# A change to a kernel

A Trainium2 kernel in raw Bass. Each change is traced through the code before it is run; then its result is given, and at the end why.

## The inputs

From the reference program:

~~~python
D_MODEL = 1024
BATCH = 1
SEQ = 512
DEPTH = 2
CHUNK = 64
Q_BLOCK = 128
D_FF = 2816
EPS = 1e-6
ROPE_BASE = 10000.0
ROPE_DIM = 32
MLA_HEADS = 8
MLA_Q_RANK = 256
MLA_KV_RANK = 128
MLA_NOPE = 64
MLA_ROPE = ROPE_DIM
MLA_V = 64
GLA_HEADS = 4
GLA_DK = 32
GLA_DV = 64
GLA_GATE_RANK = 16
GLA_TAU = 16.0
RET_HEADS = 4
RET_DK = ROPE_DIM
RET_DV = 64
MLA_WIDTH = MLA_HEADS * MLA_V
GLA_WIDTH = GLA_HEADS * GLA_DV
RET_WIDTH = RET_HEADS * RET_DV
MIX_WIDTH = MLA_WIDTH + GLA_WIDTH + RET_WIDTH
IN_SPLITS = (
    MLA_Q_RANK, MLA_KV_RANK, MLA_ROPE,
    GLA_HEADS * GLA_DK, GLA_HEADS * GLA_DK, GLA_WIDTH,
    GLA_GATE_RANK, GLA_WIDTH,
    RET_HEADS * RET_DK, RET_HEADS * RET_DK, RET_WIDTH,
    RET_WIDTH,
)
D_IN = sum(IN_SPLITS)
kernel_name = "hybrid_mla_gla_retention_macaron"
_drawn_inputs = setup_inputs
def setup_inputs(seed: int = 0) -> dict:
    key = jax.random.key(seed)
    ks = jax.random.split(key, 24)
    f32 = jnp.float32
    nrm = lambda k, shape, fan_in: jax.random.normal(k, shape, f32) * (fan_in ** -0.5)
    gain = lambda k, n: 1.0 + 0.02 * jax.random.normal(k, (DEPTH, n), f32)
    x = jax.random.normal(ks[0], (BATCH, SEQ, D_MODEL), f32)
    offset = jax.random.randint(ks[1], (BATCH, 1), 0, SEQ, dtype=jnp.int32)
    positions = offset + jnp.arange(SEQ, dtype=jnp.int32)[None, :]
    return {
        "x": x,
        "positions": positions,
        "ffn1_pre_g": gain(ks[2], D_MODEL),
        "ffn1_post_g": gain(ks[3], D_MODEL),
        "ffn1_w_gate": nrm(ks[4], (DEPTH, D_MODEL, D_FF), D_MODEL),
        "ffn1_w_up": nrm(ks[5], (DEPTH, D_MODEL, D_FF), D_MODEL),
        "ffn1_w_down": nrm(ks[6], (DEPTH, D_FF, D_MODEL), D_FF),
        "mix_pre_g": gain(ks[7], D_MODEL),
        "mix_post_g": gain(ks[8], D_MODEL),
        "w_in": nrm(ks[9], (DEPTH, D_MODEL, D_IN), D_MODEL),
        "mla_q_norm_g": gain(ks[10], MLA_Q_RANK),
        "mla_w_q_up": nrm(ks[11], (DEPTH, MLA_Q_RANK, MLA_HEADS * (MLA_NOPE + MLA_ROPE)), MLA_Q_RANK),
        "mla_kv_norm_g": gain(ks[12], MLA_KV_RANK),
        "mla_w_kv_up": nrm(ks[13], (DEPTH, MLA_KV_RANK, MLA_HEADS * (MLA_NOPE + MLA_V)), MLA_KV_RANK),
        "gla_w_gate_up": nrm(ks[14], (DEPTH, GLA_GATE_RANK, GLA_HEADS * GLA_DK), GLA_GATE_RANK),
        "gla_b_gate": 0.1 * jax.random.normal(ks[15], (DEPTH, GLA_HEADS * GLA_DK), f32),
        "gla_norm_g": gain(ks[16], GLA_DV),
        "ret_norm_g": gain(ks[17], RET_DV),
        "w_out": nrm(ks[18], (DEPTH, MIX_WIDTH, D_MODEL), MIX_WIDTH),
        "ffn2_pre_g": gain(ks[19], D_MODEL),
        "ffn2_post_g": gain(ks[20], D_MODEL),
        "ffn2_w_gate": nrm(ks[21], (DEPTH, D_MODEL, D_FF), D_MODEL),
        "ffn2_w_up": nrm(ks[22], (DEPTH, D_MODEL, D_FF), D_MODEL),
        "ffn2_w_down": nrm(ks[23], (DEPTH, D_FF, D_MODEL), D_FF),
    }
def setup_inputs(seed=0):
    import zlib
    import numpy as np
    out = dict(_drawn_inputs(seed))
    spreads = {}
    factors = {'mla_q_norm_g': 8.0,
     'mla_kv_norm_g': 7.035,
     'gla_norm_g': 14.664,
     'ret_norm_g': 15.744,
     'ffn2_pre_g': 3.818,
     'ffn2_post_g': 5.538}
    for name, (base, spread) in spreads.items():
        noise = np.random.default_rng([zlib.crc32(name.encode()), seed]).standard_normal(out[name].shape)
        drawn = base * np.exp(spread * noise) if base else spread * noise
        out[name] = __import__('jax').numpy.asarray(drawn.astype(out[name].dtype))
    for name, factor in factors.items():
        out[name] = (out[name] * factor).astype(out[name].dtype)
    return out
~~~

## The kernel

This version passes the check below. Parts that the changes do not touch are left out, as marked.

~~~python
from contextlib import ExitStack
import concourse.bass as bass
from concourse import mybir
ALU = mybir.AluOpType
ACT = mybir.ActivationFunctionType
F32 = mybir.dt.float32
F32R = mybir.dt.float32r
I32 = mybir.dt.int32
AX_X = mybir.AxisListType.X
P = 128
SEQ = 512
D = 1024
DT = D // P
# ... lines 14 to 16 left out
CHUNK = 64
NCHUNK = SEQ // CHUNK
BLK = SEQ // P
EPS = 1e-6
TAU = 16.0
HEADS = 8
NOPE, ROPE, DV = 64, 32, 64
QK = NOPE + ROPE
QR, KVR = 256, 128
GH, DK = 4, 32
GV = GH * DV
# ... lines 28 to 30 left out
IN_PAIRS, OUT_PAIRS = 8, 4
MIX_PAIRS = IN_PAIRS + OUT_PAIRS
PAIRS = 2 * FFN_PAIRS + MIX_PAIRS
SLAB = 8 * P
# ... lines 35 to 45 left out
C_QDEC = C_LOW + CHUNK
# ... lines 47 to 62 left out
QK_BANK, LIN_BANKS, OUT_BANK = 0, (1, 6), 7
RING = (2, 3, 4, 5)
STEPS = HEADS * BLK
AHEAD = 3
# ... lines 67 to 73 stand in the diff
    with ctx:
        def sb(name, shape, dt=F32, stack=ctx):
            return stack.enter_context(nc.sbuf_tensor(name, shape, dt))
        per_layer, ahead = {}, {}
        def sem(name, times, before=0):
            made = ctx.enter_context(nc.semaphore(name))
            per_layer[made], ahead[made] = times, before
            return made
        def counter(layer):
            def due(semaphore, n):
                return layer * per_layer[semaphore] + n + ahead[semaphore]
            return due
        ps = ctx.enter_context(nc.psum_tensor("ps", [P, 8, 512], F32))
        x = sb("x", [P, DT, SEQ])
        with ExitStack() as linear:
# ... lines 89 to 91 left out
            qx = sb("qx", [P, 3, 2, GH, P], F32, linear)
        s_gla, s_ret = states[:, 0], states[:, 1]
        xH = sb("xH", [P, DT, SEQ], F32R)
        xL = sb("xL", [P, DT, SEQ], F32R)
        raw = sb("raw", [P, 2, 2 * SLAB])
        WH = sb("WH", [P, 2, 2 * SLAB], F32R)
        WL = sb("WL", [P, 2, 2 * SLAB], F32R)
        rstd_x = sb("rstd_x", [P, SEQ])
# ... lines 100 to 106 left out
        ident = sb("ident", [P, P])
# ... lines 108 to 114 left out
        minus_half = sb("minus_half", [P, 32])
        rx_col = sb("rx_col", [P, BLK])
# ... lines 117 to 124 stand in the diff
        mq = sb("mq", [P, 2, SEQ])
        ckv = sb("ckv", [P, SEQ])
        krgg = sb("krgg", [P, SEQ])
        heads = sb("heads", [P, 4, SEQ])
        gq, gk, rq, rk = (heads[:, t, :] for t in range(4))
# ... lines 130 to 133 left out
        wq = sb("wq", [P, 2, HEADS * P])
# ... lines 135 to 139 left out
        eb = sb("eb", [P, SEQ])
        enb = sb("enb", [P, SEQ])
# ... lines 142 to 144 left out
        kt_gla = sb("kt_gla", [P, BLK, P])
        kt_ret = sb("kt_ret", [P, BLK, P])
# ... lines 147 to 150 left out
        v_mla = sb("v_mla", [P, BLK, HEADS * DV])
        prob = sb("prob", [P, 3, SEQ])
        probT = sb("probT", [P, 2, SEQ])
        tri = const[:, C_TRI:C_TRI + P]
        rot = const[:, C_ROT:C_ROT + P]
        decay = const[:, C_DEC:C_DEC + GH * P].rearrange("p (h i) -> p h i", h=GH)
        low = const[:, C_LOW:C_LOW + CHUNK].bitcast(I32)
        q_dec = const[:, C_QDEC:C_QDEC + CHUNK]
        k_dec = const[:, C_KDEC:C_KDEC + CHUNK]
        chunk_dec = const[:, C_CDEC:C_CDEC + 1]
        sign = const[:, C_SIGN:C_SIGN + 1]
# ... lines 162 to 167 stand in the diff
        pair_done = sem("pair_done", PAIRS, 2)
        gains_landed = sem("gains_landed", 0)
# ... lines 170 to 195 left out
        dve_step = sem("dve_step", DVE_STEPS)
# ... lines 197 to 201 left out
        in_kept = sem("in_kept", 12)
# ... lines 203 to 214 left out
        exp_ready = sem("exp_ready", 3)
# ... lines 216 to 223 left out
        cleared = sem("cleared", 1)
        qg_ready = sem("qg_ready", BLK)
# ... lines 226 to 231 left out
        gr_used = sem("gr_used", BLK)
# ... lines 233 to 238 left out
        headsH_ready = sem("headsH_ready", HEADS // 2)
        headsL_ready = sem("headsL_ready", HEADS // 2)
        vm_psum = sem("vm_psum", BLK)
        vm_kept = sem("vm_kept", BLK)
        q_psum = sem("q_psum", HEADS)
        q_kept = sem("q_kept", HEADS)
        q_ready = sem("q_ready", HEADS)
        k_psum = sem("k_psum", HEADS)
        k_kept = sem("k_kept", HEADS)
        kpe_psum = sem("kpe_psum", 1)
        kpe_copied = sem("kpe_copied", 2)
# ... lines 250 to 259 stand in the diff
            sp.dma_start(raw[:, 0, :], stream[0]).then_inc(landed[0], 16)
            sp.dma_start(gains_all[:], gains_in.rearrange("l p g -> p l g")).then_inc(gains_landed, 16)
            for c in range(4):
                sp.dma_start(x[:, 2 * c:2 * c + 2, :], x_in[:, 2 * c:2 * c + 2, :]).then_inc(x_landed[c], 16)
            sp.dma_start(raw[:, 1, :], stream[1]).then_inc(landed[1], 16)
            sp.dma_start(ident[:], consts[:, C_ID:C_ID + P]).then_inc(ident_landed, 16)
# ... lines 266 to 268 left out
            with sp.Fori(1, DEPTH * PAIRS // 2) as m:
                for slot in range(2):
                    sp.wait_ge(wH_ready, 2 * m + (slot - 1))
                    sp.wait_ge(wL_ready, 2 * m + (slot - 1))
                    sp.dma_start(raw[:, slot, :], stream[2 * m + slot]).then_inc(landed[slot], 16)
            sp.wait_ge(wH_ready, DEPTH * PAIRS - 1)
            sp.wait_ge(wL_ready, DEPTH * PAIRS - 1)
            sp.dma_start(raw[:, 0, :], stream[0]).then_inc(landed[0], 16)
# ... lines 277 to 281 left out
        def _(pe):
            mm = nc.tensor.matmul
# ... lines 284 to 292 left out
            with pe.Fori(0, DEPTH) as layer:
                due = counter(layer)
                def first_pair(p, slot, banks, stage):
                    pe.wait_ge(wH_ready, due(wH_ready, p + 1))
                    pe.wait_ge(wL_ready, due(wL_ready, p + 1))
# ... lines 298 to 394 left out
                def mixer(base, norm):
# ... lines 396 to 399 left out
                    def values_pair(i, banks):
# ... lines 401 to 403 left out
                        for b in range(BLK):
                            dst = ps[:, banks[b // 2], (b % 2) * GV:(b % 2 + 1) * GV]
                            for k in range(DT):
                                at, tok = k * GV, slice(b * P, (b + 1) * P)
# ... lines 408 to 417 left out
                    pe.wait_ge(in_kept, due(in_kept, 4))
# ... lines 419 to 427 left out
                    for c in range(BLK):
                        tok = slice(c * P, (c + 1) * P)
# ... lines 430 to 433 left out
                    pe.wait_ge(in_kept, due(in_kept, 6))
# ... lines 435 to 439 left out
                    pe.wait_ge(in_kept, due(in_kept, 8))
# ... lines 441 to 443 left out
                    for c in range(BLK):
                        tok = slice(c * P, (c + 1) * P)
# ... lines 446 to 448 left out
                    mm(ps[:, 5, :], rot, rq[:], start=True, stop=True).then_inc(rot_ready, 1)
                    pe.wait_ge(exp_ready, due(exp_ready, 3))
                    mm(ps[:, 7, :], rot, rk[:], start=True, stop=True).then_inc(rot_ready, 1)
                    pair(7, (2, 3))
                    pe.wait_ge(in_kept, due(in_kept, 10))
                    mm(ps[0:QK, 1, :], rot[NOPE:QK, 0:QK], krgg[NOPE:QK, :], start=True, stop=True).then_inc(rot_ready, 1)
                    pe.wait_ge(k_ready, due(k_ready, 3))
                    pe.wait_ge(latent_ready, due(latent_ready, 3))
                    for b in range(BLK):
                        last = nc.tensor.transpose(ps[:, 6, b * P:(b + 1) * P], zg[:, b * P:(b + 1) * P], ident[:])
                    last.then_inc(kt_psum, 1)
                    pe.wait_ge(ret_ready, due(ret_ready, 1))
                    for b in range(BLK):
                        last = nc.tensor.transpose(ps[:, 7, b * P:(b + 1) * P], ks_ret[:, b * P:(b + 1) * P], ident[:])
                    last.then_inc(kt_psum, 1)
                    def make_values(b):
                        mm(ps[:, RING[b], :], ckv[:, b * P:(b + 1) * P],
                           wkv[:].rearrange("p (h c) -> p h c", h=HEADS)[:, :, NOPE:NOPE + DV],
                           start=True, stop=True).then_inc(vm_psum, 1)
# ... lines 468 to 473 stand in the diff
                        last.then_inc(q_psum, 1)
                    def make_k(h):
                        pe.wait_ge(q_kept, due(q_kept, h + 1))
                        pe.wait_ge(q_ready, due(q_ready, h + 1))
                        at = h * (NOPE + DV)
                        mm(ps[0:NOPE, QK_BANK, :], wkv[:, at:at + NOPE], ckv[:], start=True, stop=True).then_inc(k_psum, 1)
                    def state_parts(b):
                        if b:
                            pe.wait_ge(state_ready, due(state_ready, b))
                        for c in range(2 if b < BLK - 1 else 1):
                            rows = slice(c * CHUNK, (c + 1) * CHUNK)
# ... lines 485 to 488 left out
                    def gated_scores(b):
                        tok = slice(b * P, (b + 1) * P)
                        pe.wait_ge(qg_ready, due(qg_ready, b + 1))
# ... lines 492 to 499 left out
                    def retention_scores(b):
                        tok = slice(b * P, (b + 1) * P)
# ... lines 502 to 505 left out
                    def linear_values(b):
                        pe.wait_ge(gr_ready, due(gr_ready, b + 1))
                        for kind, (attn, state) in enumerate(((attn_g, s_gla), (attn_r, s_ret))):
                            for h in range(GH):
                                rows = slice(DV * (h % 2), DV * (h % 2 + 1))
# ... lines 511 to 522 left out
                        last.then_inc(gr_used, 1)
# ... lines 524 to 540 left out
                    def linear(n):
# ... lines 542 to 546 left out
                        elif NORM_STEP < n <= NORM_STEP + 2:
                            for t in range(2):
                                linear_squares(2 * (n - NORM_STEP - 1) + t)
                        elif GATE_STEP <= n < GATE_STEP + 4:
                            linear_spread(n - GATE_STEP)
                    def scores(m):
                        h, b = divmod(m, BLK)
                        if b == 0:
                            pe.wait_ge(q_ready, due(q_ready, h + 1))
                            pe.wait_ge(k_kept, due(k_kept, h + 1))
                        if m < BLK:
                            pe.wait_ge(vm_kept, due(vm_kept, m + 1))
# ... lines 559 to 565 stand in the diff
                        last.then_inc(turned, 1)
# ... lines 567 to 581 stand in the diff
                    make_q(0)
                    pe.wait_ge(kpe_ready, due(kpe_ready, 1))
                    mm(ps[NOPE:P, LIN_BANKS[0], :], twice[NOPE:QK, :], krgg[NOPE:QK, :], start=True,
# ... lines 585 to 593 left out
                    for n in range(STEPS):
# ... lines 595 to 597 left out
                            values(n - 1)
                        if h + 2 < HEADS and b == 1:
# ... lines 600 to 617 stand in the diff
                    last.then_inc(pair_done, 1)
                    for i in range(1, OUT_PAIRS):
                        down_pair(base + IN_PAIRS + i, (slot + i) % 2, mixed(i), False, i == OUT_PAIRS - 1)
# ... lines 621 to 625 left out
        def _(act):
            af = nc.scalar.activation
            steps = [0]
            act.wait_ge(landed[0], 16)
            af(WH[:, 0, :], raw[:, 0, :], ACT.Copy).then_inc(wH_ready, 1)
            act.wait_ge(first_gains_ready, 1)
            act.wait_ge(x_ready, 1)
            af(xH[:, 0, :], x[:, 0, :], ACT.Copy, scale=first_gains[:, 0:1]).then_inc(xH_ready, 1)
            with act.Fori(0, DEPTH) as layer:
                due = counter(layer)
                steps[0] = 0
                def link(instruction):
                    steps[0] += 1
                    instruction.then_inc(act_step, 1)
                    act.wait_ge(act_step, due(act_step, steps[0]))
                def high(p, m, slot):
                    act.wait_ge(landed[slot], due(landed[slot], 16 * (m + 1)))
                    act.wait_ge(pair_done, due(pair_done, p - 1))
                    af(WH[:, slot, :], raw[:, slot, :], ACT.Copy).then_inc(wH_ready, 1)
# ... lines 645 to 661 left out
                def square(n, used, src):
                    if n >= 2:
                        act.wait_ge(sq_used, due(sq_used, used + n - 1))
                    af(sq[:, n % 2, :], src, ACT.Square).then_inc(sq_ready, 1)
                def keep_spread(stage, norm):
                    act.wait_ge(spread_ready, due(spread_ready, norm + 1))
                    af(rstd_x[:], ps[:, 6, :], ACT.Copy).then_inc(spread_kept, 1)
# ... lines 669 to 705 left out
                def mixer(base, norm):
# ... lines 707 to 721 left out
                    act.wait_ge(in_kept, due(in_kept, 3))
                    act.wait_ge(mean_ready, due(mean_ready, norm + 1))
                    for j in range(2):
                        af(sq[:, j, :], mq[:, j, :], ACT.Square).then_inc(latent_sq, 1)
                    af(acc[:], ckv[:], ACT.Square).then_inc(latent_sq, 1)
# ... lines 727 to 740 left out
                    af(kf[:], kf[:], ACT.Ln, bias=1.0).then_inc(soft_ready, 1)
# ... lines 742 to 744 left out
                    af(eb[:], ps[:, 7, :], ACT.Exp).then_inc(exp_ready, 1)
                    af(enb[:], ps[:, 7, :], ACT.Exp, scale=-1.0).then_inc(exp_ready, 1)
                    for n in range(NCHUNK):
                        tok = slice(n * CHUNK, (n + 1) * CHUNK)
                        last = af(zg[:, tok], ps[:, 7, tok], ACT.Exp, bias=b_last[:, n:n + 1], scale=-1.0)
                    last.then_inc(exp_ready, 1)
                    high_at(base + 7)
                    for t in range(4):
                        act.wait_ge(in_kept, due(in_kept, 9 + t))
                        af(gates[t][:], gates[t][:], ACT.Silu).then_inc(gate_silu, 1)
                    high_at(base + 8)
                    act.wait_ge(kt_psum, due(kt_psum, 1))
                    af(kt_gla[:].rearrange("p b f -> p (b f)"), ps[:, 6, :], ACT.Copy).then_inc(kt_kept, 1)
                    act.wait_ge(kt_psum, due(kt_psum, 2))
                    af(kt_ret[:].rearrange("p b f -> p (b f)"), ps[:, 7, :], ACT.Copy).then_inc(kt_kept, 1)
                    def keep_q(h):
# ... lines 761 to 763 left out
                        af(qT[0:NOPE, h % 2, :], ps[0:NOPE, QK_BANK, :], ACT.Copy).then_inc(q_kept, 1)
                    def keep_k(h):
                        act.wait_ge(k_psum, due(k_psum, h + 1))
                        af(kT[0:NOPE, h % 2, :], ps[0:NOPE, QK_BANK, :], ACT.Copy).then_inc(k_kept, 1)
                    def exps(m):
                        width = (m % BLK + 1) * P
                        act.wait_ge(top_ready, due(top_ready, m + 1))
                        if m >= 3:
# ... lines 772 to 787 stand in the diff
                            if part == 0:
                                act.wait_ge(gated_scored, due(gated_scored, b + 1))
                                if b >= 1:
                                    act.wait_ge(gr_used, due(gr_used, b))
                                up_scores = ps[:, LIN_BANKS[1], :].rearrange("p (h i) -> p h i", h=GH)
                                for c in range(2):
                                    r = slice(c * CHUNK, (c + 1) * CHUNK)
                                    last = af(attn_g[r, :, r], up_scores[r, :, r], ACT.Copy)
                                last.then_inc(up_kept, 1)
                            elif part == 2:
                                act.wait_ge(gr_used, due(gr_used, b + 1))
                                af(heads[:, :, b * P:(b + 1) * P],
                                   ps[:, LIN_BANKS[1], :].rearrange("p (t i) -> p t i", t=4), ACT.Copy).then_inc(o_kept, 1)
                        elif NORM_STEP <= n < NORM_STEP + 2:
                            if n == NORM_STEP:
                                act.wait_ge(o_kept, due(o_kept, BLK))
                            for t in range(2 * (n - NORM_STEP), 2 * (n - NORM_STEP) + 2):
                                if t >= 2:
                                    act.wait_ge(o_sq_used, due(o_sq_used, t - 1))
                                af(sq[:, t % 2, :], heads[:, t, :], ACT.Square).then_inc(o_sq, 1)
                        elif GATE_STEP < n <= GATE_STEP + 4:
                            t = n - GATE_STEP - 1
                            act.wait_ge(o_gated, due(o_gated, t + 1))
                            af(xH[:, 4 + t, :], heads[:, t, :], ACT.Copy).then_inc(gatedH_ready, 1)
                    for b in range(BLK):
                        act.wait_ge(vm_psum, due(vm_psum, b + 1))
                        af(v_mla[:, b, :], ps[:, RING[b], :], ACT.Copy).then_inc(vm_kept, 1)
                    keep_q(0)
                    act.wait_ge(kpe_psum, due(kpe_psum, 1))
                    for j in range(2):
                        af(kT[NOPE:P, j, :], ps[NOPE:P, LIN_BANKS[0], :], ACT.Copy).then_inc(kpe_copied, 1)
# ... lines 819 to 821 left out
                    act.wait_ge(cleared, due(cleared, 1))
                    for m in range(AHEAD):
                        exps(m)
# ... lines 825 to 832 stand in the diff
                            keep_k(h + 2)
                        linear(n)
                        if n == NORM_STEP + 2:
# ... lines 836 to 842 stand in the diff
                ffn(0, 0, 0, 0)
                mixer(FFN_PAIRS, 2)
# ... lines 845 to 847 left out
                af(xH[:, 0, :], x[:, 0, :], ACT.Copy, scale=first_gains[:, 0:1]).then_inc(xH_ready, 1)
        @block.vector
        def _(dve):
            tt, ts, stt = nc.vector.tensor_tensor, nc.vector.tensor_scalar, nc.vector.scalar_tensor_tensor
# ... lines 852 to 858 left out
            dve.wait_ge(wH_ready, 1)
            tt(WL[:, 0, :], raw[:, 0, :], WH[:, 0, :].bitcast(F32), ALU.subtract).then_inc(wL_ready, 1)
# ... lines 861 to 863 left out
            stt(xL[:, 0, :], x[:, 0, :], first_gains[:, 0:1], xH[:, 0, :].bitcast(F32), ALU.mult,
                ALU.subtract).then_inc(xL0_ready, 1)
            with dve.Fori(0, DEPTH) as layer:
                due = counter(layer)
                steps[0] = 0
                def link(instruction):
                    steps[0] += 1
                    instruction.then_inc(dve_step, 1)
                    dve.wait_ge(dve_step, due(dve_step, steps[0]))
                def lows(p, slot):
                    dve.wait_ge(wH_ready, due(wH_ready, p + 1))
# ... lines 875 to 880 stand in the diff
                        dve.wait_ge(sq_used, due(sq_used, used + n))
                        tt(acc[:], acc[:], sq[:, n % 2, :], ALU.add).then_inc(sq_used, 1)
                    else:
                        nc.vector.tensor_copy(acc[:], sq[:, 0, :]).then_inc(sq_used, 1)
                def mean_of(norm, bank, scale, eps):
                    dve.wait_ge(col_ready, due(col_ready, norm + 1))
                    ts(mean[:, 0:BLK], ps[:, bank, 0:BLK], scale, eps, ALU.mult, ALU.add).then_inc(mean_ready, 1)
                def low_first(stage):
                    dve.wait_ge(xH_ready, due(xH_ready, DT * stage + 1))
                    g = first_gains[:, 0:1] if stage == 3 else gains[:, G_PRE[stage]:G_PRE[stage] + 1]
                    stt(xL[:, 0, :], x[:, 0, :], g, xH[:, 0, :].bitcast(F32), ALU.mult,
                        ALU.subtract).then_inc(xL0_ready, 1)
                def hidden(n, f, banks, first=False):
# ... lines 894 to 899 left out
                    tt(up[:], gate[:], up[:], ALU.mult).then_inc(h_ready, 1)
                    dve.wait_ge(hH_ready, due(hH_ready, n + 1))
                    tt(hL[:, f, :], up[:], hH[:, f, :].bitcast(F32), ALU.subtract).then_inc(hL_ready, 1)
                def after(stage, norm, share):
# ... lines 904 to 910 left out
                    def norm_tile(n):
# ... lines 912 to 915 left out
                        tt(normed[n % 2][:], a, b, ALU.mult).then_inc(f_normed, 1)
# ... lines 917 to 963 left out
                def mixer(base, norm):
# ... lines 965 to 970 left out
                    def keep(bank, dst, r0=0, r1=P):
                        tt(dst[r0:r1], ps[r0:r1, bank, :], rstd_x[r0:r1, :], ALU.mult).then_inc(in_kept, 1)
# ... lines 973 to 976 left out
                    keep(1, mq[:, 1, :])
                    dve.wait_ge(pair_done, due(pair_done, base + 2))
                    keep(2, ckv)
                    keep(3, krgg, NOPE, QK + GATE_RANK)
                    dve.wait_ge(mix_landed, due(mix_landed, 16 * 7))
                    link(nc.vector.tensor_copy(sin[:], cos[:].bitcast(I32)))
                    link(ts(sin[:], sin[:], inv_freq, None, ALU.mult))
                    link(ts(cos[:], sin[:], 1.0 / TWO_PI, ROUND, ALU.mult, ALU.add))
                    link(ts(cos[:], cos[:], ROUND, None, ALU.subtract))
                    for c in (C1, C2, C3):
# ... lines 987 to 993 stand in the diff
                    link(tt(cos[:], cos[:], cos[:], ALU.mult))
                    ts(cos[:], cos[:], -2.0, 1.0, ALU.mult, ALU.add).then_inc(rope_ready, 1)
                    dve.wait_ge(pair_done, due(pair_done, base + 4))
                    keep(0, rq)
                    keep(1, rk)
                    low_at(base + 5)
                    dve.wait_ge(col_ready, due(col_ready, norm + 2))
                    ts(mean[:, 0:BLK], ps[:, 6, 0:BLK], 1.0 / QR, EPS, ALU.mult, ALU.add)
                    ts(mean[:, BLK:2 * BLK], ps[:, 6, BLK:2 * BLK], 1.0 / KVR, EPS, ALU.mult, ALU.add).then_inc(mean_ready, 1)
                    dve.wait_ge(z_ready, due(z_ready, 1))
                    dve.wait_ge(soft_ready, due(soft_ready, 1))
                    stt(zg[:], ps[:, 7, :], 0.0, kf[:], ALU.min, ALU.subtract).then_inc(log_ready, 1)
                    low_at(base + 6)
                    dve.wait_ge(cum_ready, due(cum_ready, 1))
                    nc.vector.tensor_copy(b_last[:], ps[:, 7, CHUNK - 1::CHUNK]).then_inc(b_last_ready, 1)
                    low_at(base + 7)
                    dve.wait_ge(spread_ready, due(spread_ready, norm + 2))
                    for j in range(2):
                        stt(mq[:, j, :], mq[:, j, :], gains[:, G_Q + j:G_Q + j + 1], ps[:, 6, :], ALU.mult,
                            ALU.mult).then_inc(latent_ready, 1)
                    stt(ckv[:], ckv[:], gains[:, G_KV:G_KV + 1], ps[:, 4, :], ALU.mult, ALU.mult).then_inc(latent_ready, 1)
                    dve.wait_ge(exp_ready, due(exp_ready, 3))
                    tt(kf[:], gk[:], enb[:], ALU.mult).then_inc(k_ready, 1)
                    tt(kb[:], gk[:], eb[:], ALU.mult).then_inc(k_ready, 1)
                    tt(zg[:], zg[:], gk[:], ALU.mult).then_inc(k_ready, 1)
# ... lines 1019 to 1030 left out
                    tt(ks_ret[:].rearrange("p (n i) -> p n i", n=NCHUNK), rk.rearrange("p (n i) -> p n i", n=NCHUNK),
                       k_dec.rearrange("p (o i) -> p o i", o=1).broadcast_to([P, NCHUNK, CHUNK]),
                       ALU.mult).then_inc(ret_ready, 1)
                    dve.wait_ge(pair_done, due(pair_done, base + 8))
                    keep(2, gates[2])
                    keep(3, gates[3])
                    link(turn(2, krgg, 1, NOPE, QK))
                    ts(cos[QK:P, :], sin[QK:P, :], sign[QK:P, :], None, ALU.mult).then_inc(kpe_ready, 1)
                    dve.wait_ge(kpe_ready, due(kpe_ready, 1))
                    def turn_q(h):
                        dve.wait_ge(q_psum, due(q_psum, h + 1))
# ... lines 1042 to 1056 stand in the diff
                            n = 2 * b + c
                            ds_gla, ds_ret = ps[:, LIN_BANKS[c], 0:GV], ps[:, LIN_BANKS[c], GV:2 * GV]
# ... lines 1059 to 1061 left out
                            else:
                                at = n * CHUNK + CHUNK - 1
                                stt(s_gla[:, n, :], s_gla[:, n - 1, :], eb[:, at:at + 1], ds_gla,
                                    ALU.mult, ALU.add)
# ... lines 1066 to 1083 left out
                    def decayed(b):
                        dve.wait_ge(ret_scored, due(ret_scored, b + 1))
                        if b >= 1:
                            dve.wait_ge(gr_used, due(gr_used, b))
                        tt(attn_r[:], ps[:, LIN_BANKS[0], :].rearrange("p (h i) -> p h i", h=GH), decay,
                           ALU.mult).then_inc(gr_ready, 1)
                    def gated_output(t):
# ... lines 1091 to 1096 left out
                            dve.wait_ge(spread_ready, due(spread_ready, norm + 3))
                        g = G_GLA if t < 2 else G_RET
# ... lines 1099 to 1128 stand in the diff
                        s = ps[:, RING[m % 4], :]
                        link(nc.vector.memset(s[0:CHUNK, width - CHUNK:width], MASKED))
# ... lines 1131 to 1164 stand in the diff
                ffn(0, 0, 0, 0)
                dve.sem_inc(dve_passed)
# ... lines 1167 to 1174 left out
        def _(pool):
            pool.wait_ge(start_ready, 1)
            with pool.Fori(0, DEPTH) as layer:
                due = counter(layer)
                def split_x(stage):
                    for n, k in enumerate(X_ORDER[1:], 1):
                        pool.wait_ge(xH_ready, due(xH_ready, DT * stage + n + 1))
                        nc.gpsimd.tensor_tensor(xL[:, k, :], xg[n % 2][:], xH[:, k, :].bitcast(F32),
                                                ALU.subtract).then_inc(xL_ready, 1)
# ... lines 1184 to 1196 left out
                pool.wait_ge(pair_done, due(pair_done, FFN_PAIRS + IN_PAIRS))
                pool.sem_inc(pool_passed)
# ... lines 1199 to 1216 stand in the diff
                split_x(2)
                power(6, 4)
                power(7, 4)
def pack(np, inputs):
    def tiles(w):
        return w.reshape(DT, P, w.shape[1]).transpose(1, 0, 2).reshape(P, -1)
    def rows(w):
        return w.reshape(-1, 2, P, D).transpose(0, 2, 1, 3).reshape(-1, P, 2 * SLAB)
    blocks = []
    for l in range(DEPTH):
# ... lines 1227 to 1235 left out
        mq, mkv, mkr, gq, gk, gv, gg, gr, rq, rk, rv, rg = (int(a) for a in at[:-1])
# ... lines 1237 to 1262 left out
def constants(np):
# ... lines 1264 to 1268 left out
    half = ROPE // 2
# ... lines 1270 to 1299 left out
~~~

## The check

Each version is built for the chip and then run in the instruction-level simulator with its race detector on. The run must end, and the outputs must be finite and agree with the reference within bounds. A version can fail by a data race, a semaphore race, a deadlock, NaN or inf, wrong values, a read of memory that it has not written, or a refusal by the build. The simulator fills memory that was never written with NaN and refuses most reads of bytes that still belong to an earlier tile.

## Change 1, to the kernel above

~~~diff
--- before.py
+++ after.py
@@ -67,7 +67,7 @@
 LIN_STEP = 3
 NORM_STEP = LIN_STEP + 3 * BLK
 GATE_STEP = NORM_STEP + 5
-DVE_STEPS = 120
+DVE_STEPS = 96
 ACT_STEPS = 2
 def hybrid_trunk(nc, x_in, positions, stream, gains_in, w_q_up, w_kv_up, w_gate_up, b_gate, consts, out):
     ctx = ExitStack()
@@ -117,8 +117,8 @@
         b_last = sb("b_last", [P, NCHUNK])
         top = sb("top", [P, 4])
         minus_top = sb("minus_top", [P, 4])
-        total = sb("total", [P, 4])
-        share = sb("share", [P, 4])
+        total = sb("total", [P, 2, BLK])
+        share = sb("share", [P, 2, BLK])
         with ExitStack() as hidden:
             hH = sb("hH", [P, FT, SEQ], F32R, hidden)
             hL = sb("hL", [P, FT, SEQ], F32R, hidden)
@@ -162,6 +162,7 @@
         twice = const[:, C_TWICE:C_TWICE + 2 * ROPE]
         head_sel = const[:, C_HSEL:C_HSEL + 2]
         inv_freq = const[:, C_INV:C_INV + 1]
+        pair_out = (kt_gla, kt_ret)
         landed = [sem(f"pair_landed{i}", 16 * PAIRS // 2) for i in range(2)]
         wH_ready = sem("wH_ready", PAIRS)
         wL_ready = sem("wL_ready", PAIRS)
@@ -250,10 +251,11 @@
         scored = sem("scored", HEADS * BLK)
         top_ready = sem("top_ready", HEADS * BLK)
         exped = sem("exped", HEADS * BLK)
-        prob_ready = sem("prob_ready", HEADS * BLK)
         turned = sem("turned", HEADS * BLK)
         turn_kept = sem("turn_kept", HEADS * BLK)
         valued = sem("valued", HEADS * BLK)
+        head_kept = sem("head_kept", HEADS)
+        heads_turned = sem("heads_turned", HEADS // 2)
         block = ctx.enter_context(nc.Block())
         @block.sync
         def _(sp):
@@ -468,6 +470,8 @@
                     def make_q(h):
                         if h >= 1:
                             pe.wait_ge(k_kept, due(k_kept, h))
+                        if h >= 5 and h % 2:
+                            pe.wait_ge(headsL_ready, due(headsL_ready, (h - 3) // 2))
                         for k in range(2):
                             last = mm(ps[:, QK_BANK, :], wq[:, k, h * P:(h + 1) * P], mq[:, k, :],
                                       start=k == 0, stop=k == 1)
@@ -559,7 +563,7 @@
                         mm(ps[:, RING[m % 4], 0:(b + 1) * P], qT[:, h % 2, b * P:(b + 1) * P],
                            kT[:, h % 2, 0:(b + 1) * P], start=True, stop=True).then_inc(scored, 1)
                     def turn(m):
-                        pe.wait_ge(prob_ready, due(prob_ready, m + 1))
+                        pe.wait_ge(exped, due(exped, m + 1))
                         for kk in range(m % BLK + 1):
                             last = nc.tensor.transpose(ps[:, RING[m % 4], kk * P:(kk + 1) * P],
                                                        prob[:, m % 3, kk * P:(kk + 1) * P], ident[:])
@@ -567,15 +571,21 @@
                     def values(m):
                         h, b = divmod(m, BLK)
                         pe.wait_ge(turn_kept, due(turn_kept, m + 1))
-                        if b == 0 and h % 2 == 0 and h:
-                            pe.wait_ge(headsL_ready, due(headsL_ready, h // 2))
-                        rows = slice(DV * (h % 2), DV * (h % 2 + 1))
+                        if b == 0 and h:
+                            pe.wait_ge(head_kept, due(head_kept, h))
                         for kk in range(b + 1):
-                            last = mm(ps[rows, OUT_BANK, b * P:(b + 1) * P], v_mla[:, kk, h * DV:(h + 1) * DV],
-                                      probT[:, m % 2, kk * P:(kk + 1) * P], start=kk == 0, stop=kk == b)
+                            last = mm(ps[:, OUT_BANK, b * DV:(b + 1) * DV], probT[:, m % 2, kk * P:(kk + 1) * P],
+                                      v_mla[:, kk, h * DV:(h + 1) * DV], start=kk == 0, stop=kk == b)
                         last.then_inc(valued, 1)
                     def mixed(i):
                         return [(xH[:, 2 * i + a, :], xL[:, 2 * i + a, :]) for a in range(2)]
+                    def turn_heads(i, bank):
+                        pe.wait_ge(head_kept, due(head_kept, 2 * i + 2))
+                        if bank == QK_BANK:
+                            pe.wait_ge(k_kept, due(k_kept, min(2 * i + 5, HEADS)))
+                        for b in range(BLK):
+                            last = nc.tensor.transpose(ps[:, bank, b * P:(b + 1) * P], pair_out[i % 2][:, b, :], ident[:])
+                        last.then_inc(heads_turned, 1)
                     pe.wait_ge(in_kept, due(in_kept, 12))
                     for b in range(BLK):
                         make_values(b)
@@ -600,18 +610,22 @@
                             make_q(h + 2)
                         if h + 2 < HEADS and b == 2:
                             make_k(h + 2)
+                        if h and h % 2 == 0 and b == 3:
+                            turn_heads(h // 2 - 1, QK_BANK)
                         linear(n)
                         if n + AHEAD < STEPS:
                             scores(n + AHEAD)
                         else:
                             if n + AHEAD == STEPS:
                                 pe.wait_ge(gatedL_ready, due(gatedL_ready, 4))
-                                pe.wait_ge(headsL_ready, due(headsL_ready, 1))
+                                pe.wait_ge(headsL_ready, due(headsL_ready, 3))
                                 pe.wait_ge(wH_ready, due(wH_ready, base + IN_PAIRS + 1))
                                 pe.wait_ge(wL_ready, due(wL_ready, base + IN_PAIRS + 1))
                             down_tile(base + IN_PAIRS, slot, MIX_START[n + AHEAD - STEPS], mixed(0), True, False)
                     values(STEPS - 1)
                     for d in MIX_REST:
+                        if d == 4:
+                            turn_heads(HEADS // 2 - 1, OUT_BANK)
                         if d == OUT_BANK:
                             pe.wait_ge(headsL_ready, due(headsL_ready, HEADS // 2))
                         last = down_tile(base + IN_PAIRS, slot, d, mixed(0), True, False)
@@ -772,16 +786,16 @@
                             act.wait_ge(turned, due(turned, m - 2))
                         af(prob[:, m % 3, 0:width], ps[:, RING[m % 4], 0:width], ACT.Exp, scale=QK ** -0.5,
                            bias=minus_top[:, m % 4:m % 4 + 1],
-                           accum_out=total[:, m % 4:m % 4 + 1]).then_inc(exped, 1)
+                           accum_out=total[:, m // BLK % 2, m % BLK:m % BLK + 1]).then_inc(exped, 1)
                     def keep_turn(m):
                         width = (m % BLK + 1) * P
                         act.wait_ge(turned, due(turned, m + 1))
                         if m >= 2:
                             act.wait_ge(valued, due(valued, m - 1))
                         af(probT[:, m % 2, 0:width], ps[:, RING[m % 4], 0:width], ACT.Copy).then_inc(turn_kept, 1)
-                    def keep_heads(i):
-                        act.wait_ge(valued, due(valued, 2 * BLK * (i + 1)))
-                        af(xH[:, i, :], ps[:, OUT_BANK, :], ACT.Copy).then_inc(headsH_ready, 1)
+                    def keep_heads(i, bank):
+                        act.wait_ge(heads_turned, due(heads_turned, i + 1))
+                        af(xH[:, i, :], ps[:, bank, :], ACT.Copy).then_inc(headsH_ready, 1)
                     def linear(n):
                         if LIN_STEP <= n < NORM_STEP:
                             b, part = divmod(n - LIN_STEP, 3)
@@ -825,8 +839,8 @@
                     for n in range(STEPS):
                         h, b = divmod(n, BLK)
                         keep_turn(n)
-                        if h % 2 == 0 and b == 0 and h:
-                            keep_heads(h // 2 - 1)
+                        if h and h % 2 == 0 and b == 3:
+                            keep_heads(h // 2 - 1, QK_BANK)
                         if h + 2 < HEADS and b == 1:
                             keep_q(h + 2)
                         if h + 2 < HEADS and b == 2:
@@ -836,7 +850,7 @@
                             high_at(base + 9)
                         if n + AHEAD < STEPS:
                             exps(n + AHEAD)
-                    keep_heads(HEADS // 2 - 1)
+                    keep_heads(HEADS // 2 - 1, OUT_BANK)
                     for i in range(2, OUT_PAIRS + 1):
                         high_at(base + IN_PAIRS + i)
                     after(1, base + MIX_PAIRS - 1)
@@ -875,6 +889,13 @@
                     tt(WL[:, slot, :], raw[:, slot, :], WH[:, slot, :].bitcast(F32), ALU.subtract).then_inc(wL_ready, 1)
                 def low_at(p):
                     lows(p, p % 2)
+                def low_half(p, j):
+                    if j == 0:
+                        dve.wait_ge(wH_ready, due(wH_ready, p + 1))
+                    half = slice(j * SLAB, (j + 1) * SLAB)
+                    last = tt(WL[:, p % 2, half], raw[:, p % 2, half], WH[:, p % 2, half].bitcast(F32), ALU.subtract)
+                    if j:
+                        last.then_inc(wL_ready, 1)
                 def add_square(n, ready, used):
                     dve.wait_ge(sq_ready, due(sq_ready, ready + n + 1))
                     if n:
@@ -987,7 +1008,7 @@
                         link(stt(sin[:], cos[:], -c, sin[:], ALU.mult, ALU.add))
                     ts(sin[:], sin[:], 3.1415925, -3.1415925, ALU.min, ALU.max).then_inc(angle_ready, 1)
                     dve.wait_ge(pair_done, due(pair_done, base + 3))
-                    keep(4, gq)
+                    stt(gq, ps[:, 4, :], DK ** -0.5, rstd_x[:], ALU.mult, ALU.mult).then_inc(in_kept, 1)
                     keep(5, gk)
                     low_at(base + 4)
                     dve.wait_ge(sine_ready, due(sine_ready, 2))
@@ -1042,15 +1063,6 @@
                         if h >= 2:
                             dve.wait_ge(scored, due(scored, (h - 1) * BLK))
                         tt(qT[NOPE:P, h % 2, :], ps[NOPE:P, QK_BANK, :], cos[NOPE:P, :], ALU.mult).then_inc(q_ready, 1)
-                    def queries(b):
-                        if b >= 2:
-                            dve.wait_ge(gr_used, due(gr_used, b - 1))
-                        tok = slice(b * P, (b + 1) * P)
-                        for h in range(GH):
-                            r = slice(h * DK, (h + 1) * DK)
-                            stt(qx[r, 0, b % 2, h, :], gq[r, tok], DK ** -0.5, eb[r, tok], ALU.mult, ALU.mult)
-                            last = stt(qx[r, 1, b % 2, h, :], gq[r, tok], DK ** -0.5, enb[r, tok], ALU.mult, ALU.mult)
-                        last.then_inc(qg_ready, 1)
                     def add_states(b):
                         dve.wait_ge(ds_ready, due(ds_ready, b + 1))
                         for c in range(2 if b < BLK - 1 else 1):
@@ -1099,30 +1111,27 @@
                         link(stt(heads[:, t, :], heads[:, t, :], gains[:, g:g + 1], ps[:, LIN_BANKS[t % 2], :], ALU.mult, ALU.mult))
                         tt(heads[:, t, :], heads[:, t, :], gates[t][:], ALU.mult).then_inc(o_gated, 1)
                     def linear(n):
-                        if 1 <= n < LIN_STEP:
-                            queries(n - 1)
                         if n < LIN_STEP:
                             add_states(n + 1)
                         elif n < NORM_STEP:
                             b, part = divmod(n - LIN_STEP, 3)
                             if part == 0:
-                                if 2 <= b + 1 < BLK and b >= 1:
-                                    queries(b + 1)
                                 keep_low(b)
                             elif part == 1:
                                 decayed(b)
                         elif n == NORM_STEP + 2:
                             dve.wait_ge(col_ready, due(col_ready, norm + 3))
                             ts(mean[:], ps[:, LIN_BANKS[0], 0:32], 1.0 / DV, EPS, ALU.mult, ALU.add).then_inc(mean_ready, 1)
-                            low_at(base + IN_PAIRS)
+                        if n in (NORM_STEP, NORM_STEP + 1):
+                            low_half(base + IN_PAIRS, n - NORM_STEP)
                         if GATE_STEP <= n < GATE_STEP + 4:
                             gated_output(n - GATE_STEP)
                         if GATE_STEP + 2 <= n < GATE_STEP + 6:
                             t = n - GATE_STEP - 2
                             dve.wait_ge(gatedH_ready, due(gatedH_ready, t + 1))
                             tt(xL[:, 4 + t, :], heads[:, t, :], xH[:, 4 + t, :].bitcast(F32), ALU.subtract).then_inc(gatedL_ready, 1)
-                        if n == GATE_STEP + 6:
-                            low_at(base + IN_PAIRS + 1)
+                        if n in (GATE_STEP + 7, GATE_STEP + 8):
+                            low_half(base + IN_PAIRS + 1, n - GATE_STEP - 7)
                     def tops(m):
                         width = (m % BLK + 1) * P
                         dve.wait_ge(scored, due(scored, m + 1))
@@ -1131,34 +1140,39 @@
                         link(nc.vector.reduce_max(top[:, m % 4:m % 4 + 1], s[:, 0:width], AX_X))
                         ts(minus_top[:, m % 4:m % 4 + 1], top[:, m % 4:m % 4 + 1], -(QK ** -0.5), None,
                            ALU.mult).then_inc(top_ready, 1)
-                    def probs(m):
-                        dve.wait_ge(exped, due(exped, m + 1))
-                        link(nc.vector.reciprocal(share[:, m % 4:m % 4 + 1], total[:, m % 4:m % 4 + 1]))
-                        pr = prob[:, m % 3, 0:(m % BLK + 1) * P]
-                        ts(pr, pr, share[:, m % 4:m % 4 + 1], None, ALU.mult).then_inc(prob_ready, 1)
-                    def low_heads(i):
+                    def shares(h):
+                        dve.wait_ge(exped, due(exped, BLK * (h + 1)))
+                        link(nc.vector.reciprocal(share[:, h % 2, :], total[:, h % 2, :]))
+                    def keep_head(h):
+                        dve.wait_ge(valued, due(valued, BLK * (h + 1)))
+                        tt(pair_out[h // 2 % 2][:, :, h % 2 * DV:(h % 2 + 1) * DV],
+                           ps[:, OUT_BANK, 0:BLK * DV].rearrange("p (b e) -> p b e", b=BLK),
+                           share[:, h % 2, :].rearrange("p (b o) -> p b o", o=1).broadcast_to([P, BLK, DV]),
+                           ALU.mult).then_inc(head_kept, 1)
+                    def low_heads(i, bank):
                         dve.wait_ge(headsH_ready, due(headsH_ready, i + 1))
-                        tt(xL[:, i, :], ps[:, OUT_BANK, :], xH[:, i, :].bitcast(F32),
+                        tt(xL[:, i, :], ps[:, bank, :], xH[:, i, :].bitcast(F32),
                            ALU.subtract).then_inc(headsL_ready, 1)
                     turn_q(0)
                     add_states(0)
                     turn_q(1)
-                    dve.wait_ge(cleared, due(cleared, 1))
                     for m in range(AHEAD):
                         tops(m)
-                    probs(0)
                     for n in range(STEPS):
                         h, b = divmod(n, BLK)
-                        if n + 1 < STEPS:
-                            probs(n + 1)
-                        if h % 2 == 0 and b == 0 and h:
-                            low_heads(h // 2 - 1)
+                        if h and b == 0:
+                            keep_head(h - 1)
+                        if b == 2:
+                            shares(h)
+                        if h and h % 2 == 0 and b == 3:
+                            low_heads(h // 2 - 1, QK_BANK)
                         if h + 2 < HEADS and b == 1:
                             turn_q(h + 2)
                         linear(n)
                         if n + AHEAD < STEPS:
                             tops(n + AHEAD)
-                    low_heads(HEADS // 2 - 1)
+                    keep_head(HEADS - 1)
+                    low_heads(HEADS // 2 - 1, OUT_BANK)
                     for i in range(2, OUT_PAIRS + 1):
                         low_at(base + IN_PAIRS + i)
                     after(1, norm + 3, 1.0)
@@ -1199,18 +1213,26 @@
                 nc.gpsimd.memset(qx[:].rearrange("p a b h i -> p (a b h i)"), 0.0).then_inc(cleared, 1)
                 pool.wait_ge(cleared, due(cleared, 1))
                 def queries(b):
-                    for h in range(GH):
-                        r = slice(h * DK, (h + 1) * DK)
-                        last = nc.gpsimd.tensor_tensor(
-                            qx[r, 2, b % 2, h, :].rearrange("p (c i) -> p c i", c=2),
-                            rq[r, b * P:(b + 1) * P].rearrange("p (c i) -> p c i", c=2),
-                            q_dec[r, :].rearrange("p (o i) -> p o i", o=1).broadcast_to([DK, 2, CHUNK]), ALU.mult)
+                    if b >= 2:
+                        pool.wait_ge(gr_used, due(gr_used, b - 1))
+                    tok = slice(b * P, (b + 1) * P)
+                    for kind, (q, decays) in enumerate(((gq, eb), (gq, enb), (rq, None))):
+                        for h in range(GH):
+                            r = slice(h * DK, (h + 1) * DK)
+                            if decays is not None:
+                                last = nc.gpsimd.tensor_tensor(qx[r, kind, b % 2, h, :], q[r, tok], decays[r, tok], ALU.mult)
+                            else:
+                                last = nc.gpsimd.tensor_tensor(
+                                    qx[r, kind, b % 2, h, :].rearrange("p (c i) -> p c i", c=2),
+                                    q[r, tok].rearrange("p (c i) -> p c i", c=2),
+                                    q_dec[r, :].rearrange("p (o i) -> p o i", o=1).broadcast_to([DK, 2, CHUNK]), ALU.mult)
+                        if kind == 1:
+                            last.then_inc(qg_ready, 1)
                     last.then_inc(qr_ready, 1)
                 pool.wait_ge(mix_landed, due(mix_landed, 16 * 7))
+                pool.wait_ge(exp_ready, due(exp_ready, 3))
                 pool.wait_ge(ret_ready, due(ret_ready, 1))
                 for b in range(BLK):
-                    if b >= 2:
-                        pool.wait_ge(gr_used, due(gr_used, b - 1))
                     queries(b)
                 power(4, 32)
                 power(5, 4)
~~~

### Trace

1. The hunks, in order:
- `DVE_STEPS` 120 to 96.
- `total`, `share` become `[P, 2, BLK]`; `pair_out = (kt_gla, kt_ret)`.
- `prob_ready` goes; `head_kept` (8) and `heads_turned` (4) arrive.
- PE: `make_q` gains a `headsL_ready` wait; `turn` waits `exped`; `values` writes `[token, DV]` in bank 7; `turn_heads` transposes pairs into bank 0 or 7.
- ACT: `accum_out` index; `keep_heads(i, bank)` at b == 3.
- DVE: `low_half`; `gq` is scaled when kept; `queries` and `probs` removed; `shares`, `keep_head` added; the `cleared` wait removed.
- Pool: `queries` fills all three kinds of `qx` and increments `qg_ready`.

2. Link count. `probs` linked once for each of 32 steps; `shares` links once for each of 8 heads. 120 - 32 + 8 = 96, so `due(dve_step, ...)` stays exact in the second layer. `head_kept` gets 8 and `heads_turned` gets 3 + 1 = 4, equal to their declarations. `qg_ready` gets one at `kind == 1` per block, 4 = BLK.

3. Shapes and values. `probT[:, m % 2, kk*P:...]` is [key, query], `v_mla` is [key, 64]; the product is [query, 64] at columns b*64. `keep_head` views 256 columns as [P, 4, 64], multiplies by `share[:, h % 2, :]` broadcast on e, and writes the pair's half of `[P, 4, 128]`. Transposing `[:, b, :]` gives [channel, query] at b*P, the layout `xH[:, i, :]` had before. The share is per query, so scaling after the product equals scaling before it. One PSUM and one SBUF input for the DVE is legal. In bank 7 each group's start clears bits for the whole bank, but groups b = 0..3 close one after another, and the Trainium skill's PSUM page says data are kept when bits are cleared.

4. Could `total` be overwritten before `shares` reads it? `shares(0)` at n = 2 waits `exped` 4: `exps(3)` is issued at ACT n = 0 and needs only `tops(3)` at DVE n = 0, so no cycle. Slot 0 is rewritten by `exps(8)`, behind `top_ready` 9, from `tops(8)` at DVE n = 5, after the linked reciprocal. For h = 7, `shares(7)` at n = 30 precedes the final `keep_head(7)`. `share` slot 0 is rewritten at n = 10, after `keep_head(0)` at n = 4, with waited links of `tops` between on the same engine.

5. `probs` took its `exped` wait away from DVE. What leaned on it? `tops(n+3)` overwrites `minus_top[:, (n+3) % 4]`, last read by `exps(n-1)`. Take n = 5: `tops(8)` waits `scored` 9; PE issues `scores(8)` after `values(4)`, which waited `turn_kept` 5; ACT's `keep_turn(4)` comes behind `turned` 5, and PE's `turn(4)` waited `exped` 5. The old reader is finished. `prob` slot reuse still has the `turned, m - 2` wait, and `turn(m)` now reads what ACT wrote under `exped`.

6. Bank 7. `values(4)` waits `head_kept` 1; `keep_head(0)` at DVE n = 4 waits `valued` 4, from `values(3)` at PE n = 4, which needs `turn_kept` 4 from ACT n = 3. A middle trip: `values(16)` waits `head_kept` 4, given at DVE n = 16 after `values(15)`. The order has no cycle. For head 0, ACT's read of bank 7 into `kt_ret` precedes `keep_turn(0)` on ACT's FIFO, so `turn_kept` 1 covers it.

7. `pair_out` aliases live buffers: are `kt_gla` and `kt_ret` still read? `state_parts` reads them. DVE runs `add_states(0)` before the loop and 1, 2, 3 at n = 0, 1, 2, each waiting `ds_ready, b + 1`; `keep_head(0)` comes at n = 4, so all those matmuls are over. Reuse: `keep_head(4)` at n = 20 rewrites `kt_gla`, and `low_heads(0)` at n = 11 had already waited through `headsH_ready` to `heads_turned` 1. `keep_head(6)` at n = 28 follows `low_heads(1)` at n = 19. Next layer's ACT write to both comes after its own `heads_turned` 4 wait.

8. Bank 0. `turn_heads(0, 0)` at PE n = 11 waits `head_kept` 2 (DVE n = 8) and `k_kept` 5 (ACT n = 10). `make_k(4)` had waited `q_kept` and `q_ready` 5, so both readers of the q product are done too. i = 1 waits 7, made at n = 18; i = 2 waits min(9, 8) = 8. The next writers: `make_q(5)` waits `headsL_ready` (5 - 3)//2 = 1, `make_q(7)` waits 2, and the down tiles at n = 29 wait 3, given at DVE n = 27. ACT and DVE do not read the turned pair together, since `low_heads` waits `headsH_ready`.

9. Last pair. `turn_heads(3, 7)` needs `head_kept` 8; DVE's `keep_head(7)` needs `valued` 32, issued before the `MIX_REST` loop. ACT's `keep_heads(3, 7)` and DVE's `low_heads` follow, and `d == OUT_BANK` waits `headsL_ready` 4. `MIX_START` and `MIX_REST` are not printed; the turn happens only if 4 precedes 7 in `MIX_REST`. Bank 4 serves step 29 (RING[1] = 3), 30 (RING[2] = 4), so it is natural for the rest list, but this stays unseen. `mixed(0)` uses tiles 0 and 1, covered by the wait for 3.

10. Pool as writer of `qx`. Does it see `gq`, `eb`, `enb`? `exp_ready` 3 covers the exponentials. `gq` is written by DVE well before `ks_ret`, with waited links between, and `ret_ready` comes from that later DVE instruction. The scale moved to `gq` appears once. Slot reuse at b = 2 waits `gr_used` 1, at b = 3 waits 2. ACT overwrites `heads` block b only after `gr_used` b + 1, which comes after the scores of b, thus after Pool's reads. Cores: the Trainium skill's GPSIMD page warns that consecutive Pool instructions are no barrier, but each query product reads nothing that another Pool query wrote, and an increment needs all eight cores, which take instructions in order. The earlier memset is closed by Pool's own `cleared` wait. Operands are SBUF only.

11. Removed `cleared` wait on DVE. DVE no longer writes `qx`. `add_states(0)` already ran ahead of that wait. `keep_low` and `decayed` wait `gated_scored` and `ret_scored`, which descend from `qg_ready` and `qr_ready`, raised by Pool after the clear.

12. `low_half`. Pair base+8 is split at n = 15, 16; ACT issued `high_at(base + 8)` before the heads, so its wait is met. Pair base+9 is split at n = 27, 28, and ACT's `high_at(base+9)` is at n = 17. Only the second half increments `wL_ready`, on a FIFO engine, and SP cannot refill `raw` until then; the two halves cover 2 * SLAB.

13. The tensors grow by 32 bytes a partition; semaphores grow by one. Neither threatens a limit that can be computed here.

14. No fault found. The riskiest new access is `keep_head` writing `kt_gla` at n = 4, closed by `dve.wait_ge(ds_ready, due(ds_ready, b + 1))` for b = 3; next is the transposes into bank 0, closed by the `k_kept` wait in `turn_heads` and the `headsL_ready` waits in `make_q` and before the down tiles. Residual risk lies in the unprinted `MIX_REST` and PE linear schedule. The forecast is a pass.

Verdict before the run: it passes the check (chance of passing: 85 in 100).

### Result

The version passed the check.

## Why change 1 passed

A near version failed with a data race:

~~~text
PsumBankConflict: PSUM bank conflict (core 0): PE WRITE(ps) and the earlier Activation READ(ps) both use PSUM bank 0, partitions 0-31, and nothing orders them: the earlier instruction is Activation instruction #229 and engine PE is only synchronized with Activation instructions through #228.
Prior Instruction I-3895 : ACT Activation wait:S[k_psum]>=R[Activation_tmp_3877] out=[dt.float32@kT_set:[[1024, 64], [1, 512]]] in=[dt.float32@ps_set:[[4096, 64], [1, 512]], 0, 1, 0] func=ActivationFunctionType.Copy  update:S[k_kept]++1
[cut]
~~~

From that version to this one:

~~~diff
--- before.py
+++ after.py
@@ -582,4 +582,6 @@
                     def turn_heads(i, bank):
                         pe.wait_ge(head_kept, due(head_kept, 2 * i + 2))
+                        if bank == QK_BANK:
+                            pe.wait_ge(k_kept, due(k_kept, min(2 * i + 5, HEADS)))
                         for b in range(BLK):
                             last = nc.tensor.transpose(ps[:, bank, b * P:(b + 1) * P], pair_out[i % 2][:, b, :], ident[:])
~~~

The easiest place to break was PSUM bank 0, which now carries the q product, the k product and the transposes of a finished head pair. `turn_heads(0, QK_BANK)` is issued at PE n = 11. One step earlier PE issues `make_k(4)`, and ACT's `keep_k(4)` reads `ps[0:NOPE, QK_BANK, :]`.

Without the added lines, PE waits for `head_kept` 2 and, through `values(10)`, for `turn_kept` 11. ACT raises that in `keep_turn(10)`, and `keep_k(4)` is its next instruction in the loop. The near version's message fits this: the prior instruction is an Activation copy from bank 0 into `kT` that updates `k_kept`, #229, while PE is synchronized only through #228. The message does not print the trip; i = 0 is likely.

`pe.wait_ge(k_kept, due(k_kept, min(2 * i + 5, HEADS)))` closes it: it waits for 5, 7 and 8 at n = 11, 19 and 27. The count 5 is `keep_k(4)` and 7 is `keep_k(6)`. At n = 27, `keep_k(7)` was issued at ACT n = 22, so the cap of 8 fits.

The rule comes from the message, and the Trainium skill's PSUM page agrees: two engines may not use one bank and quadrant together. The other side is held by the `headsL_ready` waits in `make_q` and before the down tiles.

On a chip. No chip run of this version is shown, and a pass in the simulator leaves that open.

The trace in hindsight. The forecast was right. Step 8 decided it: it took the `k_kept` counts 5, 7 and 8 and found both the earlier readers and the next writers of bank 0 ordered. Two statements are false. Step 4 says that `exps(3)` "needs only `tops(3)`"; for m >= 3 it also waits `turned` m - 2, here 1, from `turn(0)`, which needs only `exped` 1, so there is still no cycle. Step 9 says "Bank 4 serves step 29 (RING[1] = 3)". Step 29 uses RING[1], bank 3; bank 4 serves step 30. The conclusions drawn from them hold all the same.

Step 9 left the order in `MIX_REST` open; the pass shows that the last pair is turned before its wait. Step 11 rested on left-out lines for `keep_low` and for the `qr_ready` wait, and step 7 on the unprinted increment of `ds_ready`; the simulator reported nothing there.

To carry over. When a new PE write joins a PSUM bank that other engines still drain, find each such engine's last reader issued before it, and check that PE waits, directly or through another engine, on that reader's own count or on that of a later compute instruction or drain of its engine, since a wait met by the instruction just before it on the same engine is one short.
